# A change to a kernel

A Trainium2 kernel in raw Bass. Each change is traced through the code before it is run; then its result is given, and at the end why.

## The inputs

From the reference program:

~~~python
D_MODEL = 1024
BATCH = 1
SEQ = 1024
DEPTH = 1
DEC_BATCH = 8
DEC_SEQ = 8
PAST_LEN = 4096
PAGE_SIZE = 128
ATTN_HEADS = 4
QK_DIM = 64
V_DIM = 2 * QK_DIM
ATTN_WIDTH = ATTN_HEADS * V_DIM
QK_COLS = ATTN_HEADS * 2 * QK_DIM
ROT_DIM = QK_DIM // 4
ROPE_THETA = 500000.0
Q_BLOCK = 128
RG_WIDTH = D_MODEL - ATTN_WIDTH
RG_BLOCKS = 8
RG_BLOCK_W = RG_WIDTH // RG_BLOCKS
RG_C = 8.0
CONV_WIDTH = 4
MIX_WIDTH = ATTN_WIDTH + RG_WIDTH
IN_WIDTH = 2 * QK_COLS + ATTN_WIDTH + 2 * RG_WIDTH
PEER_HEADS = 8
PEER_KEYS = 128
PEER_EXPERTS = PEER_KEYS * PEER_KEYS
PEER_TOPK = 16
PEER_QHALF = 128
PEER_BLOCK = 128
PLE_DIM = 256
LN_EPS = 1e-5
DEEPNORM_ALPHA = (2.0 * DEPTH) ** 0.25
DEEPNORM_BETA = (8.0 * DEPTH) ** -0.25
kernel_name = 'hybrid_diffattn_rglru_peer_step'
~~~

## The kernel

This version passes the check below. Parts that the changes do not touch are left out, as marked.

~~~python
import math
from collections import namedtuple
from contextlib import ExitStack
import concourse.bass as bass
from concourse import mybir
F32 = mybir.dt.float32
I32 = mybir.dt.int32
U32 = mybir.dt.uint32
ALU = mybir.AluOpType
BF16 = mybir.dt.bfloat16
ACT = mybir.ActivationFunctionType
AX_X = mybir.AxisListType.X
P = 128
D = 1024
KC = D // P
SEQ = 1024
NT = SEQ // P
DB, DS = 8, 8
SR = DB * DS
PAST, PAGE = 4096, 128
NPG = PAST // PAGE
H, QK, VD = 4, 64, 128
AW = H * VD
RW = D - AW
RC = RW // P
# ... lines 26 to 29 left out
PH, PK, TOPK = 8, 128, 16
NGT = 4
NDT = NT - NGT
NR = 3
# ... lines 34 to 44 left out
        self.eng, self.sem, self.n = eng, sem, 0
# ... lines 46 to 54 left out
def rows(dram, start, n):
    return dram[bass.ds(start, n), :]
def head_of(a, h):
    return a["peer_wq"].rearrange("(k p) n -> p k n", p=P)[:, :, 2 * PK * h:2 * PK * (h + 1)]
def program(nc, a, o):
    top = ExitStack()
    def maker(ctx):
        def sb(name, shape, dt=F32):
            return ctx.enter_context(nc.sbuf_tensor(name, shape, dt))
        def ps(name, shape=(P, 512)):
            return ctx.enter_context(nc.psum_tensor(name, list(shape), F32))
        sems = []
        def sem(name):
            sems.append(nc.alloc_semaphore(name=name))
            return sems[-1]
        def give_back():
            if sems:
                nc.clear_and_free_semaphores(sems)
                nc.all_engine_barrier()
        ctx.callback(give_back)
        return sb, ps, sem
    with top:
        sb, _, sem = maker(top)
        ident = sb("ident", [P, P])
        nlam = sb("nlam", [P, 1])
        g_row = sb("g_row", [P, VD])
        smask = sb("smask", [P, DS])
        cbase = sb("cbase", [P, H * DS])
        hmask = sb("hmask", [P, H])
        sel = sb("sel", [P, H * DS])
        qTs = sb("qTs", [P, H, SR])
        kTs = sb("kTs", [P, H, SR])
        mixS = sb("mixS", [P, KC, SR])
        x1_d = nc.dram_tensor("x1_scratch", (SEQ + SR, D), F32, kind="Internal").ap()
        ffn_d = nc.dram_tensor("ffn_scratch", (NGT * P, D), F32, kind="Internal").ap()
# ... lines 90 to 95 stand in the diff
        s_wq = [sem(f"s_wq{n}") for n in range(NR)]
        room = wq[:].rearrange("p k n -> p (k n)")
        kT, qT, v_all, spare = [room[:, n * 4 * D:(n + 1) * 4 * D] for n in range(4)]
        x1Td = kT.rearrange("p (k t) -> p k t", k=KC)
# ... lines 100 to 102 left out
        with ExitStack() as c1:
            sb1, _, _ = maker(c1)
# ... lines 105 to 109 left out
            mixR = sb1("mixR", [P, RC, SEQ])
            with ExitStack() as c2:
                sb2, _, sem2 = maker(c2)
# ... lines 113 to 116 left out
                def load_w_in(sp):
                    sp.dma_start(xrow, rows(a["x_prompt"], 0, P)).then_inc(s_x, 16)
# ... lines 119 to 129 left out
                constants(nc, a, maker, ident, nlam, g_row, causal, smask, cbase, hmask, sel, rgp, hba, sp4, rope,
                          load_w_in)
                projection(nc, a, o, maker, ident, rgp, hba, sp4, rope, qTs, kTs, mixS, mixR, kT, qT, v_all,
                           w_in, s_w, xrow, s_x, spare, load_w_rest)
            mixA = sb1("mixA", [P, H, SEQ])
            sb1, _, sem1 = maker(c1)
            w_out, g1, b1 = sb1("w_out", [P, KC, D]), sb1("g1", [P, D]), sb1("b1", [P, D])
            s_wo = sem1("s_wo")
            zeros = sb1("zeros", [P, 2 * D])
            def load_w_out(sp):
                wv = a["w_out"].rearrange("(k p) n -> p k n", p=P)
                for k in range(KC):
                    sp.dma_start(w_out[:, k, :], wv[:, k, :]).then_inc(s_wo, 16)
                sp.dma_start(g1[:], a["ln1_g"].to_broadcast([P, D])).then_inc(s_wo, 16)
                sp.dma_start(b1[:], a["ln1_b"].to_broadcast([P, D])).then_inc(s_wo, 16)
            def load_wq(sp):
# ... lines 146 to 153 stand in the diff
        lq = sb("lq", [P, 4, QK])
        raw = sb("raw", [8 * RC, P])
        smT = sb("smT", [DS, P])
        w = sb("w", [P, 12, RC])
        e = sb("e", [P, 4])
        bank = ps("c_bank")
        bank2 = ps("c_bank2")
# ... lines 161 to 167 left out
        with nc.Block() as block:
            @block.sync
            def _(sp):
                for n, name in enumerate(("lambda_q1", "lambda_k1", "lambda_q2", "lambda_k2")):
                    sp.dma_start(lq[:, n, :], a[name].to_broadcast([P, QK])).then_inc(s_ld, 16)
                sp.dma_start(g_row[:], a["subln_g"].to_broadcast([P, VD])).then_inc(s_ld, 16)
# ... lines 174 to 183 left out
            def _(pool):
                pool.memset(ident[:], 0.0).then_inc(s_pool, 1)
# ... lines 186 to 188 left out
                pool.affine_select(out=ident[:], in_=ident[:], compare_op=ALU.not_equal, fill=1.0, base=0,
# ... lines 190 to 195 left out
            def _(pe):
                pe.wait_ge(s_pool, 5)
                pe.wait_ge(s_ld, 160)
                pe.transpose(bank[:, 0:8 * RC], raw[:], ident[0:8 * RC, 0:8 * RC]).then_inc(s_pe, 1)
                pe.transpose(bank2[:, 0:DS], smT[:], ident[0:DS, 0:DS]).then_inc(s_pe, 1)
# ... lines 201 to 209 left out
            def _(dve):
# ... lines 211 to 216 left out
                ch.add(dve.tensor_scalar(g_row[:], g_row[:], 1.0 - LAM_INIT, None, ALU.mult))
                dve.wait_ge(s_pe, 2)
                ch.add(dve.tensor_copy(rgp[:], bank[:, 0:8 * RC]))
                ch.add(dve.tensor_copy(smask[:], bank2[:, 0:DS]))
                ch.add(dve.tensor_reduce(sel[:], ident[:].rearrange("p (n j) -> p j n", n=4), AX_X, ALU.add))
# ... lines 222 to 258 left out
def projection(nc, a, o, maker, ident, rgp, hba, sp4, rope, qTs, kTs, mixS, mixR, kT, qT, v_all,
               w_in, s_w, xrow, s_x, spare, ahead):
    with ExitStack() as ctx:
        sb, ps, sem = maker(ctx)
# ... lines 263 to 284 left out
        B = [ps(f"p_bank{n}") for n in range(8)]
        s_rg = sem("s_rg")
        s_zero = sem("s_zero")
        s_st = sem("s_st")
# ... lines 289 to 296 left out
        with nc.Block() as block:
            @block.sync
            def _(sp):
# ... lines 300 to 305 left out
                sp.dma_start(tail[:, 0, :], a["state_conv"]).then_inc(s_st, 16)
                sp.dma_start(tail[0:DB, 1, :], a["state_h"]).then_inc(s_st, 16)
                def out_tile(t, R, kd, vd, v_src, at):
                    sp.wait_ge(s["rope"], t + 1)
                    sp.dma_start(rows(kd, at, R), qk[0:R, AW:2 * AW]).then_inc(s["kout"], 16)
                    sp.wait_ge(s["vev"], t + 1)
                    sp.dma_start(rows(vd, at, R), v_src).then_inc(s["vout"], 16)
                def prompt_tile(t):
                    sp.wait_ge(s["xps"], 2 * t + 2)
                    sp.dma_start(xrow[:], rows(xrow_d[0], t * P + P, P)).then_inc(s["x"], 16)
# ... lines 316 to 341 left out
            def _(pe):
# ... lines 343 to 352 left out
                def rg_gates(t, R):
# ... lines 354 to 357 left out
                    for m, (bank, done) in enumerate(((Rb, "r"), (Ib, "i"))):
# ... lines 359 to 361 left out
                        last.then_inc(s[done], 1)
                def channel_major(t, R, bank, col, done):
# ... lines 364 to 367 left out
                    last.then_inc(s[done], 1)
                def token_major(R, bank, col, done):
# ... lines 370 to 372 left out
                    last.then_inc(s[done], 1)
                def tile(t, R, before):
# ... lines 375 to 395 left out
                    for bank, at, done in ((B[5], 0, "qTp"), (B[6], AW, "kTp")):
# ... lines 397 to 399 left out
                        last.then_inc(s[done], 1)
# ... lines 401 to 416 left out
                pe.wait_ge(s_st, 32)
# ... lines 418 to 432 left out
            def _(act):
# ... lines 434 to 438 left out
                def rg_tail(t, R, L, dec_t):
                    G = R // L
# ... lines 441 to 506 left out
            def _(dve):
# ... lines 508 to 513 left out
                def rg_tail(t, R, L, dec_t, inp_t, hb_t, y_dst):
                    G = R // L
# ... lines 516 to 543 left out
                def conv(t, R, L, xr_t, carry):
                    G = R // L
# ... lines 546 to 583 left out
                def prompt_y(t):
                    return lambda c: mixR[:, c, bass.ds(t * P, P)].rearrange("p (g l) -> p g l", g=1)
# ... lines 586 to 615 left out
                rg_tail(NT, SR, DS, decs, inps, hbs,
                        lambda c: mixS[:, RC + c, :].rearrange("p (g l) -> p g l", g=DB))
                dve.wait_ge(s["hT"], 2)
                for c in range(RC):
                    ch.add(dve.tensor_copy(cst[:, c, :].rearrange("p (g j) -> p g j", g=DB),
# ... lines 621 to 627 stand in the diff
        qz = sb("qz", [P, NQ, 2, P])
        pm = [spare[:, n * 2 * SEQ:(n + 1) * 2 * SEQ].rearrange("p (m t) -> p m t", m=2) for n in range(2)]
        squares = [sb(f"squares{n}", [P, VD]) for n in range(2)]
# ... lines 631 to 634 left out
        mx = sb("mx", [P, NT, 2])
        nb = sb("nb", [P, NT, 2])
        z = sb("z", [P, NT, 2])
        rz = sb("rz", [P, NT, 2])
        ss = sb("ss", [P, 3, H * NT])
        res = [sb(f"res{n}", [P, D]) for n in range(2)]
        S = [ps(f"a_s{m}", (P, 2 * 512)) for m in range(2)]
        TB = [ps(f"a_t{n}") for n in range(2)]
        OB = [ps(f"a_o{n}") for n in range(2)]
        B = [[S[n][:, 512 * h:512 * h + 512] for h in range(2)] for n in range(2)]
        XB = OB
        ln = LayerNorm(sb, sem, "ln1", g1, b1)
        s_res = [sem(f"s_m_res{n}") for n in range(2)]
        s_st = [sem(f"s_m_st{n}") for n in range(2)]
        sx = {n: sem("s_m_" + n) for n in ("mm", "sum", "x1", "ch", "xt", "xe")}
        TILES = list(range(NGT, NT)) + list(range(NGT))
# ... lines 651 to 657 left out
        def wait(eng, sm, value):
            if not isinstance(value, int) or value > 0:
                eng.wait_ge(sm, value)
# ... lines 661 to 668 left out
        with nc.Block() as block:
            @block.sync
            def _(sp):
                def load(g):
                    sp.dma_start(res[g % 2][:], rows(a["x_prompt"], TILES[g] * P, P)).then_inc(s_res[g % 2], 16)
                ahead(sp)
                sp.wait_ge(s["zero"], 2)
                for g in gate_d:
                    flat = g.rearrange("(p e) t -> p (e t)", p=P)
                    for n in range(0, PK * P, 2 * D):
# ... lines 679 to 691 stand in the diff
            def _(pool):
                def take(hd, i):
                    for m in range(2):
# ... lines 695 to 713 left out
            def _(pe):
                def scores(hd, i):
                    G = hd * NT + i
                    pe.wait_ge(s["qh"], G + 1)
                    for m in range(2):
                        wait(pe, s["exp"], 2 * G - 1 + m if not (isinstance(hd, int) and hd + i == 0) else 0)
                        for c in range(0, (i + 1) * P, 512):
                            n = min(512, (i + 1) * P - c)
                            pe.matmul(S[m][:, c:c + n], qz[:, i % NQ, m, :],
# ... lines 723 to 726 left out
                        pe.matmul(S[m][:, i * P:i * P + P], ident16[:], causal16[:], start=False,
                                  stop=True).then_inc(s["s"], 1)
                def turn(hd, k):
                    pe.wait_ge(s["w"], hd * NT + k + 1)
                    for g, js in enumerate(blocks(k)):
                        wait(pe, s["te"], hd * NG + (groups[k - 1] if k else 0))
                        for j in js:
                            last = pe.transpose(TB[g][:, (j - 4 * g) * P:(j - 4 * g) * P + P],
                                                w[k % 2][:, j * P:j * P + P], ident[:])
# ... lines 736 to 747 left out
                def heads_turn(g):
                    wait(pe, s["ote"], g - 1)
                    pe.wait_ge(s["on"], g + 1)
                    for hd in range(H):
                        last = pe.transpose(TB[g % 2][:, hd * P:hd * P + P], oh[:, hd * NT + TILES[g], :], ident[:])
                    last.then_inc(s["ot"], 1)
                def half_mix(g, h, src, k0):
                    T = TILES[g]
                    for k in range(H):
                        last = pe.matmul(B[g % 2][h], src[:, k, T * P:T * P + P],
                                         w_out[:, k0 + k, h * 512:h * 512 + 512],
                                         start=(k0 > 0 and k == 0), stop=(k0 == 0 and k == H - 1))
                    return last
                def x1_turn(g):
                    pe.wait_ge(sx["x1"], g + 1)
                    wait(pe, sx["xe"], 2 * g)
                    for h in range(2):
                        for c in range(4):
                            k = 4 * h + c
                            last = pe.transpose(XB[h][:, c * P:c * P + P], res[g % 2][:, k * P:k * P + P], ident[:])
                        last.then_inc(sx["xt"], 1)
                walk(pe, steps)
                pe.wait_ge(s_wo, 16 * (KC + 2))
                pe.wait_ge(s["exp"], 2 * H * NT)
                for h in range(2):
                    half_mix(0, h, mixR, H)
                for g in range(4):
                    heads_turn(g)
                    if g % 2:
                        half_mix(1, g // 2, mixR, H)
                for g in range(NT):
                    wait(pe, sx["sum"], g - 1)
                    if g > 1:
                        for h in range(2):
                            half_mix(g, h, mixR, H)
                    pe.wait_ge(s["ote"], g + 1)
                    for h in range(2):
                        last = half_mix(g, h, mixA, 0)
                        if h == 1:
                            last.then_inc(sx["mm"], 1)
                        if g == 0:
                            for n in range(4 + 2 * h, 6 + 2 * h):
# ... lines 790 to 795 stand in the diff
                    G = hd * NT + i
                    wait(act, s["w"], G - 1)
                    for m in range(2):
                        act.wait_ge(s["nb"], 2 * G + m + 1)
                        act.activation(pm[i % 2][:, m, 0:(i + 1) * P], S[m][:, 0:(i + 1) * P], ACT.Exp,
# ... lines 801 to 823 left out
                for g in range(NT):
                    T = TILES[g]
# ... lines 826 to 828 left out
                def x1_turned(g):
                    for h in range(2):
                        act.wait_ge(sx["xt"], 2 * g + h + 1)
                        act.activation(x1Td[:, 4 * h:4 * h + 4, g * P:g * P + P],
                                       XB[h][:].rearrange("p (c t) -> p c t", c=4), ACT.Copy).then_inc(sx["xe"], 1)
                for g in range(NT):
                    if 0 <= g - 1 < NDT:
# ... lines 836 to 838 left out
            def _(dve):
                ch = Chain(dve, s["ch"])
                def maxima(hd, i):
                    for m in range(2):
                        dve.wait_ge(s["s"], 2 * (hd * NT + i) + m + 1)
                        ch.add(dve.tensor_reduce(mx[:, i, m:m + 1], S[m][:, 0:(i + 1) * P], AX_X, ALU.max))
# ... lines 845 to 864 left out
                dve.tensor_copy(ident16[:], ident[:]).then_inc(s["m16"], 1)
# ... lines 866 to 879 left out
                for T in TILES:
                    for n in range(T, H * NT, NT):
                        last = dve.scalar_tensor_tensor(out=oh[:, n, :], in0=oh[:, n, :], scalar=ss[:, 0, n:n + 1],
                                                        in1=g_row[:], op0=ALU.mult, op1=ALU.mult)
                    last.then_inc(s["on"], 1)
                chx = Chain(dve, sx["ch"])
                dve.wait_ge(s_wo, 16 * (KC + 2))
                for g in range(NT):
                    n = g % 2
                    dve.wait_ge(s_res[n], 16 * (g // 2 + 1))
                    dve.wait_ge(sx["mm"], g + 1)
                    for h in range(2):
                        part = res[n][:, h * 512:h * 512 + 512]
# ... lines 893 to 896 left out
                    last.then_inc(sx["sum"], 1)
                    dve.wait_ge(sx["sum"], g + 1)
                    ln.run(dve, chx, g, P, res[n]).then_inc(sx["x1"], 1)
# ... lines 900 to 933 left out
def mix_matmul(pe, banks, mc, w_out, R):
    for h in range(2):
        for k in range(KC):
# ... lines 937 to 943 stand in the diff
    NCH = PK
    NGR = NCH // 4
    UN, NOH, NPB, NRX = 4, 2, 4, 2
    NC = 4 * TOPK + (TOPK - 4) * 4
    NBAT = 2 * PH
    GP = 4
    NG = NPG // GP
    KEYS = PAST + DS
# ... lines 952 to 954 left out
    with ExitStack() as ctx:
        sb, ps, sem = maker(ctx)
# ... lines 957 to 984 left out
        first, first2 = sb("first", [P, TOPK]), sb("first2", [P, TOPK])
        idx_all = sb("idx_all", [P, NGT + 1, PH, TOPK], I32)
        gt_all = sb("gt_all", [P, NGT + 1, PH, TOPK])
# ... lines 988 to 994 stand in the diff
        ident2 = sb("ident2", [P, SR])
        pcol = sb("pcol", [P, 1])
        idf = sb("idf", [P, UN, TOPK])
        slot_of = sb("slot_of", [P, NSC, PH, TOPK], I32)
# ... lines 999 to 1008 left out
        gd = carve([P, NDT, PH, TOPK])
        i12d = [carve([P, NDT, PH, TOPK]) for n in range(2)]
# ... lines 1011 to 1013 left out
        x1Td = wq[:].rearrange("p k n -> p (k n)")[:, 0:4 * D].rearrange("p (k t) -> p k t", k=KC)
        carve = carver(wq[:].rearrange("p k n -> p (k n)")[:, 4 * D + NR * KC * 2 * PK:])
        S = carve([P, KEYS])
        x1T = [x1Td, v_flat[:, 0:4 * D].rearrange("p (k t) -> p k t", k=KC)]
# ... lines 1018 to 1031 left out
        def work(e):
            return LATE if e == NBAT else WORK[e % 2]
# ... lines 1034 to 1049 left out
        w_out = w_room.rearrange("p (k n) -> p k n", k=KC)
        x1S = w_room[:, 0:KC * SR].rearrange("p (k t) -> p k t", k=KC)
        ln = LayerNorm(sb, sem, "ln1s", xb[0], u[2])
        room = wq[:].rearrange("p k n -> p (k n)")
# ... lines 1054 to 1057 left out
        G = [room([P, NDT, 4, P]) for n in range(2)]
        gA = [room([P, DT]) for n in range(2)]
        Vd = [w_room[:, n * D:(n + 1) * D] for n in range(NVD)]
        acc = k_room[:, 0:NDT * D].rearrange("p (m d) -> p m d", m=NDT)
        WT = [e_room[:, n * 4 * DT:(n + 1) * 4 * DT].rearrange("p (c t) -> p c t", c=4) for n in range(2)]
        wg = wq[:, :, 0:D]
        wp = wq[:, 0:2, D:2 * D]
        gb, b2, g2 = [wq[:, n, D:2 * D] for n in (2, 4, 7)]
        carve = carver(wq[:, 6, D:2 * D])
        pr, prT = [carve([P, PLE]) for n in range(3)], carve([P, PLE // P, P])
        x2 = [w_room[:, n * D:(n + 1) * D] for n in (0, 2, 4)]
        f = [w_room[:, n * D:(n + 1) * D] for n in (1, 3, 5)]
        x2T = [e_room[:, n * D:(n + 1) * D].rearrange("p (k t) -> p k t", k=KC) for n in range(2)]
        ln2 = LayerNorm(sb, sem, "ln2", g2, b2)
        B = [ps(f"e_b{n}") for n in range(8)]
        ACC, QB, TB, KB, SB_, OB = B[0:2], B[2], B[3], B[4:6], B[6], B[7]
        HOT = [B[3], B[7]]
        TQ, AQ, OQ = B[2:4], B[4:6], (B[0:2], B[6:8])
        s_u = [sem(f"s_u{n}") for n in range(NU)]
        s_v = [sem(f"s_v{n}") for n in range(NV)]
        s_ud = [sem(f"s_ud{n}") for n in range(NUD)]
        s_vd = [sem(f"s_vd{n}") for n in range(NVD)]
# ... lines 1080 to 1083 left out
        ringS = [(ring[(PH + h) % NR], s_wq[(PH + h) % NR], 16 * ((PH + h) // NR + 1)) for h in range(NR)]
        ringX = [v_flat[:, n * 2 * D:(n + 1) * 2 * D].rearrange("p (k c) -> p k c", k=KC) for n in range(NRX)]
        ringS += [(ringX[n], s_wx[n], 16) for n in range(NRX)]
        ringS += [(room, done, count + 16) for room, done, count in ringS[:PH - NR - NRX]]
# ... lines 1088 to 1094 left out
        s_st = [sem(f"s_st{n}") for n in range(3)]
        names = ("kr", "kt", "kte", "zero", "const", "xt", "xTa", "xTd", "q", "qe", "qs", "sc", "sce", "rk",
                 "tk", "dts", "ex", "pt", "pgfree", "ktp", "ktpe", "S", "Se", "qst", "sn", "mx", "sx", "cj",
                 "wt", "wte", "wn", "wne", "vn", "O", "Oe", "ch", "tick", "atick", "ptick", "stick",
                 "fs", "wo", "mm", "sum", "nsq", "nsd", "on", "ot", "x1", "xg", "xst", "xs", "gb", "w2", "x2",
# ... lines 1100 to 1103 left out
        def wait(eng, sm, value):
            if value > 0:
                eng.wait_ge(sm, value)
        def turned(bank, R):
            return bank[:].rearrange("p (c t) -> p c t", c=4)[:, :, 0:R]
        def load_xn(eng, n):
            eng.dma_start(xn[n], rows(x1_d, n * P, P)).then_inc(s_xn[n], 16)
        def x_turn_pe(pe, n):
# ... lines 1112 to 1115 left out
            for r, (bank, done) in enumerate(((B[2], "xTa"), (B[3], "xTd"))):
                wait(pe, s[done], n)
                for c in range(4):
                    k = 4 * r + c
                    last = pe.transpose(bank[:, c * P:c * P + P], xn[n][:, k * P:k * P + P], ident[:])
# ... lines 1121 to 1127 left out
        def keys_pe(pe, t):
# ... lines 1129 to 1131 left out
            for c in range(4):
                m = 4 * t + c
                last = pe.transpose(B[2 + t % 2][:, c * P:c * P + P], v[6 + m // 8][:, (m % 8) * P:(m % 8) * P + P], ident[:])
# ... lines 1135 to 1139 left out
        def q_pe(pe, e, y):
            m, k = y // KC, y % KC
            h, group = BATCH[e]
            if y == 0:
                pe.wait_ge(s_wq[h % NR], 16 * (h // NR + 1))
# ... lines 1145 to 1148 left out
                wait(pe, s["qe"], 2 * (e - 1) + m + 1)
            last = pe.matmul(B[m][:], ring[h % NR][:, k, m * P:m * P + P], x1T[group][:, k, :],
                             start=(k == 0), stop=(k == KC - 1))
# ... lines 1152 to 1158 stand in the diff
            b = h // UN
            room, done, count = ringS[h]
            if h == 0 and m == 0:
                pe.wait_ge(s["xSa"], 1)
                pe.wait_ge(s["xSd"], 1)
            if m == 0:
                pe.wait_ge(done, count)
            if h % UN == 0 and m == 0:
                pe.wait_ge(s["qe"], 2 * (NBAT - 1) + b + 1)
# ... lines 1168 to 1173 left out
        def sample_q_act(act, b):
            act.wait_ge(s["qs"], UN * (b + 1))
            act.wait_ge(s["sc"], 2 * (NBAT - 2) + 2)
            act.activation(qTt[NBAT % 2][:, b, :], B[b][:], ACT.Copy).then_inc(s["qe"], 1)
        def score_pe(pe, e, r):
# ... lines 1179 to 1184 left out
            for n in range(2):
                i = 2 * r + n
                for m in range(2):
                    at = (2 * n + m) * PK
                    if e < NBAT:
# ... lines 1190 to 1311 left out
        LATE_G = NG + NPB
# ... lines 1313 to 1315 left out
        def page_free(sp, at, n):
            i, r = at // TURNS, at % TURNS
            if r < NG:
                sp.wait_ge(s["ktp"], i * NPG + r * GP + n + 1)
            elif n == 0:
                G = r if r < LATE_G else r + 1
                sp.wait_ge(s["pgfree"], i * NG + G - NG + 1)
        def pages(sp, i, between):
            for G in range(2 * NG):
                between(G)
                at = turn_of(i, G)
                dst, done = (late_pages, s_late) if G == LATE_G else (pg[at % NPB], s_pg[at % NPB])
                src = a["cache_k"] if G < NG else a["cache_v"]
                if G == NG:
                    wait(sp, s["O"], i)
                    sp.dma_start(vnew[:], rows(o["v_sample"], i * DS, DS)).then_inc(s["vn"], 16)
                if G == LATE_G:
                    sp.wait_ge(s["S"], i * (NG + 1) + NG)
                for n in range(GP):
# ... lines 1335 to 1338 left out
                    sp.dma_start(dst[:, n, :], src[bass.ds(page * PAGE, PAGE), :]).then_inc(done, 16)
# ... lines 1340 to 1346 left out
        def queries_act(act, i):
            act.wait_ge(s["S"], i * (NG + 1))
# ... lines 1349 to 1354 left out
            act.activation(kst, kTs[:, :, bass.ds(i * DS, DS)], ACT.Copy).then_inc(s["qst"], 1)
        def page_turn_pe(pe, i, g, n):
            src = page_group(pe, i, g)
            c = g * GP + n
            wait(pe, s["ktpe"], i * NPG + max(c - 1, 0))
# ... lines 1360 to 1362 left out
        def page_turn_act(act, i, g, n):
            c = g * GP + n
            if n == 0:
                act.wait_ge(s["S"], i * (NG + 1) + g)
                if g == 0 and i:
                    act.wait_ge(s["pgfree"], (i - 1) * NG + NPB + 1)
            act.wait_ge(s["ktp"], i * NPG + c + 1)
            act.activation(kTp[:, :, n * P:n * P + P], KB[c % 2][:].rearrange("p (h t) -> p h t", h=H),
                           ACT.Copy).then_inc(s["ktpe"], 1)
        def scores_pe(pe, i, g):
            pe.wait_ge(s["ktpe"], i * NPG + (g + 1) * GP)
# ... lines 1374 to 1379 left out
            last.then_inc(s["S"], 1)
        def scores_act(act, i, g):
            if g == 0:
                act.wait_ge(s["O"], i)
            act.wait_ge(s["S"], i * (NG + 1) + g + 1)
            act.activation(S[:, g * GP * P:(g + 1) * GP * P], SB_[:], ACT.Copy).then_inc(s["Se"], 1)
        def new_keys_pe(pe, i):
# ... lines 1387 to 1390 left out
            last.then_inc(s["S"], 1)
        def new_keys_dve(dve, i):
            dve.wait_ge(s["S"], i * (NG + 1) + NG + 1)
            dve.tensor_tensor(S[:, PAST:KEYS], SB_[:, 0:DS], smask[:], ALU.add).then_inc(s["sn"], 1)
        def softmax_dve(dve, ch, i, part):
            if part == 0:
                dve.wait_ge(s["Se"], i * NG + NG)
                dve.wait_ge(s["sn"], i + 1)
                ch.add(dve.tensor_reduce(sm[:, 0:1], S, AX_X, ALU.max))
                ch.sync()
                dve.tensor_scalar(sm[:, 1:2], sm[:, 0:1], -QK ** -0.5, None, ALU.mult).then_inc(s["mx"], 1)
            else:
                dve.wait_ge(s["sx"], i + 1)
                ch.add(dve.reciprocal(sm[:, 3:4], sm[:, 2:3]))
                ch.sync()
                dve.tensor_scalar(cj[:], cbase[:], sm[:, 3:4], None, ALU.mult).then_inc(s["cj"], 1)
        def softmax_act(act, i):
            act.wait_ge(s["mx"], i + 1)
            act.activation(S, S, ACT.Exp, bias=sm[:, 1:2], scale=QK ** -0.5,
                           accum_out=sm[:, 2:3]).then_inc(s["sx"], 1)
        def weights_pe(pe, i, g):
            if g == 0:
                pe.wait_ge(s["cj"], i + 1)
                pe.wait_ge(s["ktpe"], i * NPG + NPG)
                pe.sem_inc(s["tick"], 1)
                pe.matmul(SB_[0:DS, 0:H * DS], S[:, PAST:KEYS], cj[:], start=True, stop=True).then_inc(s["wn"], 1)
            pe.wait_ge(s["wte"], i * NG + g)
            pe.sem_inc(s["tick"], 1)
            for n in range(GP):
                c = (g * GP + n) * P
                last = pe.matmul(KB[0][:, n * H * DS:(n + 1) * H * DS], S[:, c:c + P], cj[:], start=True, stop=True)
# ... lines 1422 to 1445 left out
        def heads_dve(dve, ch, i):
# ... lines 1447 to 1449 left out
            ch.add(dve.tensor_scalar(om, head(0), hmask[:, 0:1], None, ALU.mult))
            for h in range(1, H):
                ch.sync()
                last = dve.scalar_tensor_tensor(out=om, in0=head(h), scalar=hmask[:, h:h + 1], in1=om,
# ... lines 1454 to 1465 left out
        Q_FIRST = 0
        FOLD, O_NORM, O_TURN, O_MIX, S_TURN = MIXED + 1, MIXED + 2, MIXED + 3, MIXED + 6, MIXED + 8
# ... lines 1468 to 1477 left out
        QE = sum(len(qs) for x, qs in QUAD_AT.items() if x <= FOLD)
        MADE_AT = {x: [q + 2 for q in qs if q + 2 < NQUAD] for x, qs in QUAD_AT.items()}
        MADE_AT[SPLIT + 1] = [0, 1]
# ... lines 1481 to 1490 stand in the diff
                if y % KC == KC - 1:
                    Q_DONE[e, y // KC] = x
                step += 1
# ... lines 1494 to 1508 stand in the diff
                    slot, used = first_slot, 0.0
                while used + 1.3 * len(MADE_AT.get(slot, ())) >= 2.5 or (slot < MIXED and slot % SEQ_SLOTS in (16, 17)):
                    slot, used = slot + 1, max(0.0, used - 2.9)
# ... lines 1512 to 1552 left out
        def scatter_pool(pool, h):
            pool.wait_ge(s["tk"], DENSE_AT[h] + 1)
            if h == 0:
                pool.wait_ge(s_gz, 16 * NSC * PK * P // (2 * D))
            for j in range(TOPK):
                for m in range(NSC):
                    if j == 0:
                        wait(pool, s_gs[m], 16 * TOPK * h)
                    pool.indirect_dma_start(gate_d[m].rearrange("e (t o) -> (e t) o", o=1),
                                            bass.IndirectOffsetOnAxis(ap=slot_of[:, m, h, j:j + 1], axis=0),
                                            gd[:, m, h, j:j + 1], None, compute_op=ALU.add).then_inc(s_gs[m], 16)
        def split_pe(pe):
            pe.wait_ge(s["tk"], DENSE_AT[PH - 1] + 1)
            pe.wait_ge(s["xTd"], UN)
            for n, src in enumerate((i12d[0][:, NSC, :, :], i12d[1][:, NSC, :, :], gd[:, NSC, :, :])):
                last = pe.transpose(B[3][:, n * P:n * P + P], src.rearrange("p h k -> p (h k)"), ident[:])
# ... lines 1569 to 1613 left out
        def quad_act(act, q):
# ... lines 1615 to 1620 left out
            if n == GB // 4 - 1:
                act.wait_ge(s["ge"], q + 1)
                act.dma_start(rows(hot_d, b * PK, PK), gst).then_inc(s_gst, 16)
# ... lines 1624 to 1629 left out
        def norm_dve(dve, ch):
# ... lines 1631 to 1645 left out
            dve.tensor_tensor(oS, oS, g_row[0:H * DS].unsqueeze(1).to_broadcast(wide), ALU.mult).then_inc(s["on"], 1)
# ... lines 1647 to 1654 left out
        def mix_turn_dve(dve):
            dve.wait_ge(s["ot"], 1)
            dve.tensor_copy(mixS[:, 0:H, :].rearrange("p h (b q) -> p h b q", b=DB),
                            SB_[:, 0:DB * H * DS].rearrange("p (b h q) -> p h b q", b=DB, h=H)).then_inc(s["sum"], 1)
        def mix_pe(pe):
            pe.wait_ge(s["sum"], 1)
            pe.wait_ge(s["wo"], 16 * KC)
            mix_matmul(pe, KB, mixS, w_out, SR).then_inc(s["mm"], 1)
# ... lines 1663 to 1685 left out
        def first_pe(pe, x):
# ... lines 1687 to 1701 left out
            step = {FOLD: fold_pe, O_TURN: mix_turn_pe, O_MIX: mix_pe, S_TURN: sample_turn_pe}.get(x)
# ... lines 1703 to 1706 left out
        def refill(act, f):
            act.dma_start(ring[f % NR], head_of(a, (f + NR) % PH)).then_inc(s_wq[f % NR], 16)
        def first_act(act, x):
# ... lines 1710 to 1724 left out
            if S_Q <= x < S_Q + PH - NR - NRX:
                act.wait_ge(s["qs"], x - S_Q + 1)
                room, done, _ = ringS[x - S_Q]
                act.dma_start(room, head_of(a, NR + NRX + x - S_Q)).then_inc(done, 16)
# ... lines 1729 to 1736 left out
            step = {O_NORM: norm_act, O_MIX + 1: lambda act: ln.deviation(act, 0, SR), S_TURN: sample_turn_act}.get(x)
# ... lines 1738 to 1773 left out
        def load_v(sp, c):
            wait(sp, s["dO"], 2 * NDT * (c // 4 - 1))
# ... lines 1776 to 1813 left out
        def dense_gate_dve(dve, c):
            n = c // 4
            if c % 4 == 0:
                dve.wait_ge(s_g[n % 2], 16 * NDT * (n // 2 + 1))
                wait(dve, s["dO"], 2 * NDT * (n - 1))
# ... lines 1819 to 1839 left out
        def dense_add_dve(dve, n, m):
            i = n * NDT + m
            for b in range(2):
                dve.wait_ge(s["dO"], 2 * i + b + 1)
                wait(dve, s["dadd"], 2 * (i - NDT) + b + 1)
                part = acc[:, m, b * 512:b * 512 + 512]
                if i == 0 and b == 0:
                    dve.wait_ge(s["tk"], NBAT + 1)
# ... lines 1848 to 1885 left out
        def gather_pool(pool, x):
            if x < NPOS:
# ... lines 1888 to 1890 left out
                if x == NGT * PH * TOPK:
                    pool.wait_ge(s["tk"], NBAT + 1)
# ... lines 1893 to 1915 left out
        def gates_dve(dve, k):
            t, h = gather_tile(k)
            if k == NGT * PH:
                dve.wait_ge(s["tk"], NBAT + 1)
# ... lines 1920 to 1936 left out
        def load_x(sp, t):
            wait(sp, s["ufree"], TOPK * PH * (t - 1))
            if t < NGT:
                sp.dma_start(xb[t % 2][:], rows(x1_d, t * P, P)).then_inc(s_xb[t % 2], 16)
            else:
                for h in range(2):
                    sp.dma_start(xb[t % 2][h * SR:(h + 1) * SR, :], rows(x1_d, SEQ, SR)).then_inc(s_xb[t % 2], 16)
        def store_f(sp, t):
            sp.wait_ge(s["vfree"], TOPK * PH * (t + 1))
            sp.dma_start(rows(ffn_d, t * P, P), facc[t % 2][:]).then_inc(s_fst[t % 2], 16)
# ... lines 1947 to 1955 left out
        def out_load(sp, q):
# ... lines 1957 to 1960 left out
            sp.dma_start(row(q)[0:R, :], rows(x1_d, T * P, R)).then_inc(s_in[n], 16)
            if T < NGT - 1:
                sp.wait_ge(s_fst[T % 2], 16 * (T // 2 + 1))
                if q > 2:
                    sp.wait_ge(s_st[n], 16 * (q // 3))
                sp.dma_start(f[n][0:R, :], rows(ffn_d, T * P, R)).then_inc(s_in[n], 16)
        def out_load_p(sp, q):
# ... lines 1968 to 1972 left out
            sp.dma_start(pr[n][0:R, :], rows(src, at, R)).then_inc(s_pr[n], 16)
        def out_store(sp, q):
# ... lines 1975 to 1978 left out
            sp.dma_start(rows(dst, at, R), f[n][0:R, :]).then_inc(s_st[n], 16)
        def loaded(q):
            return sum(32 if ORDER[p] < NGT - 1 else 16 for p in range(q % 3, q + 1, 3) if p)
        def out_turn_pe(pe, q):
            R = rows_at(q)
            if q == 0:
                pe.wait_ge(s["dTe"], 2 * NCH)
                pe.wait_ge(s["dO"], 2 * NDT * (NGR - 1))
# ... lines 1987 to 1993 left out
        def out_turn_act(act, q):
            R = rows_at(q)
            if q == 0:
                act.wait_ge(s["dO"], 2 * NDT * (NGR - 1))
# ... lines 1998 to 2001 left out
        def out_turn_p_pe(pe, q):
            R, n = rows_at(q), q % 3
            if q == 0:
                pe.wait_ge(s["dadd"], 2 * NGR * NDT)
# ... lines 2006 to 2059 left out
        def out_norm_dve(dve, ch, q):
# ... lines 2061 to 2064 left out
            elif T < NT:
                dve.wait_ge(s["dadd"], 2 * NGR * NDT)
# ... lines 2067 to 2077 left out
        def out_bias_dve(dve, q, h):
# ... lines 2079 to 2084 left out
            if h == 0:
                wait(dve, s_st[n], 16 * (q // 3))
# ... lines 2087 to 2099 left out
                                     op0=ALU.mult, op1=ALU.add).then_inc(s["y"], 1)
        with nc.Block() as block:
            @block.sync
            def _(sp):
                def rows_between(G):
                    if G == 1:
                        kv = a["peer_keys"].rearrange("(g q p) d -> g p q d", q=8, p=P)
                        for g in range(2):
                            sp.dma_start(v[6 + g].rearrange("p (q d) -> p q d", q=8), kv[g]).then_inc(s["kr"], 16)
                        for n in range(2):
                            load_xn(sp, n)
# ... lines 2111 to 2118 stand in the diff
                sp.dma_start(x1n[0:SR, :], a["x_sample"]).then_inc(s["x1"], 16)
                sp.dma_start(ln.g[0:SR, :], a["ln1_g"].to_broadcast([SR, D])).then_inc(s["xg"], 16)
                sp.dma_start(ln.b[0:SR, :], a["ln1_b"].to_broadcast([SR, D])).then_inc(s["xg"], 16)
                wv = a["w_out"].rearrange("(k p) n -> p k n", p=P)
                for k in range(KC):
                    if k == 6:
                        sp.wait_ge(s["ot"], 1)
                    sp.dma_start(w_out[:, k, :], wv[:, k, :]).then_inc(s["wo"], 16)
                sp.wait_ge(s["xst"], 1)
                sp.dma_start(rows(x1_d, SEQ, SR), x1n[0:SR, :]).then_inc(s["xs"], 16)
# ... lines 2129 to 2134 left out
                for c in range(4):
                    load_v(sp, c)
                load_x(sp, 1)
                load_g(sp, 0)
            @block.gpsimd
            def _(pool):
                pool.memset(qst, 0.0)
                pool.iota(iota[:], pattern=[[1, PK]], base=0, channel_multiplier=0,
                          allow_small_or_imprecise_dtypes=True).then_inc(s["zero"], 1)
                pool.iota(pcol[:], pattern=[[0, 1]], base=0, channel_multiplier=1,
                          allow_small_or_imprecise_dtypes=True).then_inc(s["zero"], 1)
                for h in range(PH):
# ... lines 2147 to 2157 left out
            def _(dve):
                ch = Chain(dve, s["ch"])
                dve.wait_ge(s["zero"], 2)
                ch.add(dve.tensor_tensor(ident2[:], ident[:, 0:SR], ident[:, SR:P], ALU.add))
# ... lines 2162 to 2172 left out
        with nc.Block() as block:
            @block.sync
            def _(sp):
                for x in range(NCH):
                    slot_sp(sp, x)
                    if x == 16:
                        sp.wait_ge(s["tk"], NBAT + 1)
# ... lines 2180 to 2185 left out
                sp.wait_ge(s["dO"], 2 * NDT * (NGR - 1))
# ... lines 2187 to 2197 left out
                sp.wait_ge(s["dO"], 2 * NDT * NGR)
# ... lines 2199 to 2205 left out
                for n in range(3):
                    sp.wait_ge(s_st[n], 16 * len(range(n, NQ, 3)))
# ... lines 2208 to 2351 left out
~~~

## The check

Each version is built for the chip and then run in the instruction-level simulator with its race detector on. The run must end, and the outputs must be finite and agree with the reference within bounds. A version can fail by a data race, a semaphore race, a deadlock, NaN or inf, wrong values, a read of memory that it has not written, or a refusal by the build. The simulator fills memory that was never written with NaN and refuses most reads of bytes that still belong to an earlier tile.

## Change 1, to the kernel above

~~~diff
--- before.py
+++ after.py
@@ -90,6 +90,8 @@
         gate_d = [nc.dram_tensor(f"gate_scratch{n}", (PK * PK, P), F32, kind="Internal").ap() for n in range(NSC)]
         hot_d = nc.dram_tensor("gate_hot", (P // GB * PK, PK * GB), F32, kind="Internal").ap()
         s_gz = sem("s_gz")
+        pt = sb("pt", [1, DB * PAST // PAGE], I32)
+        s_pt, s_x1st = sem("s_pt"), sem("s_x1st")
         wq = sb("wq", [P, KC, 2 * PH * PK])
         ring = [wq[:].rearrange("p k n -> p (k n)")[:, 4 * D + n * KC * 2 * PK:4 * D + (n + 1) * KC * 2 * PK]
                 .rearrange("p (k c) -> p k c", k=KC) for n in range(NR)]
@@ -146,8 +148,9 @@
                 for h in range(NR):
                     sp.dma_start(ring[h], head_of(a, h)).then_inc(s_wq[h], 16)
             prompt_attention_mix(nc, a, maker, ident, nlam, g_row, causal, kT, qT, v_all, mixA, spare, load_w_out, zeros,
-                                 gate_d, s_gz, mixR, x1_d, w_out, g1, b1, s_wo, load_wq, x1Td)
-        peer(nc, a, o, maker, ident, cbase, smask, hmask, sel, g_row, qTs, kTs, mixS, x1_d, ffn_d, gate_d, hot_d, s_gz, wq, ring, s_wq)
+                                 gate_d, s_gz, mixR, x1_d, w_out, g1, b1, s_wo, load_wq, x1Td, ring, s_wq, pt, s_pt, s_x1st)
+        peer(nc, a, o, maker, ident, cbase, smask, hmask, sel, g_row, qTs, kTs, mixS, x1_d, ffn_d, gate_d, hot_d, s_gz, wq, ring, s_wq, pt, s_pt,
+             s_x1st)
 def constants(nc, a, maker, ident, nlam, g_row, causal, smask, cbase, hmask, sel, rgp, hba, sp4, rope, ahead):
     with ExitStack() as ctx:
         sb, ps, sem = maker(ctx)
@@ -621,7 +624,7 @@
                                            xrs[:, c, :, DS:DS + CW - 1]))
                 dve.tensor_copy(hst[:], hbs[:, :, :, DS:DS + 1].rearrange("p c g o -> p c (g o)")).then_inc(s["stc"], 1)
 def prompt_attention_mix(nc, a, maker, ident, nlam, g_row, causal, kT, qT, v_all, mixA, spare, ahead, zeros, gate_d, s_gz,
-                         mixR, x1_d, w_out, g1, b1, s_wo, load_wq, x1Td):
+                         mixR, x1_d, w_out, g1, b1, s_wo, load_wq, x1Td, ring, s_wq, pt, s_pt, s_x1st):
     with ExitStack() as ctx:
         sb, ps, sem = maker(ctx)
         NQ = 4
@@ -679,13 +682,15 @@
                         sp.dma_start(flat[:, n:n + 2 * D], zeros[:]).then_inc(s_gz, 16)
                 for g in range(2):
                     load(g)
+                sp.dma_start(pt[:], a["page_table"]).then_inc(s_pt, 16)
                 sp.wait_ge(s["o"], H * NT)
                 load_wq(sp)
                 for g in range(NT):
                     sp.wait_ge(sx["x1"], g + 1)
-                    sp.dma_start(rows(x1_d, TILES[g] * P, P), res[g % 2][:]).then_inc(s_st[g % 2], 16)
-                    sp.wait_ge(s_st[g % 2], 16 * (g // 2 + 1))
+                    done = s_st[g % 2] if g + 2 < NT else s_x1st
+                    sp.dma_start(rows(x1_d, TILES[g] * P, P), res[g % 2][:]).then_inc(done, 16)
                     if g + 2 < NT:
+                        sp.wait_ge(done, 16 * (g // 2 + 1))
                         sp.wait_ge(sx["xt"], 2 * min(g + 1, NDT))
                         load(g + 2)
             @block.gpsimd
@@ -790,6 +795,13 @@
                                 heads_turn(n)
                     if 0 <= g - 1 < NDT:
                         x1_turn(g - 1)
+                pe.wait_ge(sx["sum"], NT - 1)
+                pe.wait_ge(sx["xe"], 2 * NDT)
+                pe.wait_ge(s_wq[0], 16)
+                for m in range(2):
+                    for k in range(KC):
+                        pe.matmul(B[0][m], ring[0][:, k, m * P:m * P + P], x1Td[:, k, :],
+                                  start=(k == 0), stop=(k == KC - 1))
             @block.scalar
             def _(act):
                 def exps(hd, i):
@@ -937,7 +949,7 @@
             last = pe.matmul(banks[h][0:R, :], mc[:, k, 0:R], w_out[:, k, h * 512:h * 512 + 512],
                              start=(k == 0), stop=(k == KC - 1))
     return last
-def peer(nc, a, o, maker, ident, cbase, smask, hmask, sel, g_row, qTs, kTs, mixS, x1_d, ffn_d, gate_d, hot_d, s_gz, wq, ring, s_wq):
+def peer(nc, a, o, maker, ident, cbase, smask, hmask, sel, g_row, qTs, kTs, mixS, x1_d, ffn_d, gate_d, hot_d, s_gz, wq, ring, s_wq, pt, s_pt, s_x1st):
     NU, NV, NUD, NVD = 4, 8, 3, 8
     LAG, WEIGH = 7, 5
     DT = NDT * P
@@ -988,7 +1000,6 @@
         act16 = [sb(f"act{n}", [P, TOPK]) for n in range(2)]
         gi = [sb(f"gi{n}", [P, TOPK]) for n in range(2)]
         w16 = [sb(f"w16{n}", [P, TOPK]) for n in range(2)]
-        pt = sb("pt", [1, DB * NPG], I32)
         sm = sb("sm", [P, 4])
         cj = sb("cj", [P, H * DS])
         rs = sb("rs", [H * DS, 3, DB])
@@ -1152,7 +1163,7 @@
             if k == KC - 1:
                 last.then_inc(s["q"], 1)
         def q_act(act, e, m):
-            act.wait_ge(s["q"], 2 * e + m + 1)
+            wait(act, s["q"], 2 * (e - 1) + m + 1)
             wait(act, s["sc"], 2 * (e - 2) + 2)
             act.activation(qTt[e % 2][:, m, :], B[m][:], ACT.Copy).then_inc(s["qe"], 1)
         def sample_q_pe(pe, h, m):
@@ -1481,10 +1492,11 @@
         S_Q = S_TURN + 1
         S_SCORE = S_Q + 9
         Q_AT, Q_DONE = {}, {}
-        x, step = Q_FIRST, 0
+        Q_DONE[0, 0] = Q_DONE[0, 1] = 0
+        x, step = Q_FIRST, 2 * KC
         while step < NBAT * 2 * KC:
             c = x % SEQ_SLOTS
-            n = 8 if x < 2 else 0 if x < 8 else 3 if 16 <= c < 20 else 0 if c % 8 == 7 or c in (3, 11, 27) else 1
+            n = 2 if x < 5 else 0 if x < 8 else 3 if 16 <= c < 20 else 0 if c % 8 == 7 or c in (3, 11, 27) else 1
             for _ in range(min(n, NBAT * 2 * KC - step)):
                 e, y = step // (2 * KC), step % (2 * KC)
                 Q_AT.setdefault(x, []).append((e, y))
@@ -1494,15 +1506,15 @@
             x += 1
         Q_OUT, SCORE_AT, SCORED_AT, RANK, EXP_AT = {}, {}, {}, {}, {}
         for (e, m), x in Q_DONE.items():
-            Q_OUT[x + 1] = (e, m)
+            Q_OUT[x + 1 if e else m] = (e, m)
         for e in range(NBAT + 1):
             for r in range(2):
-                x = Q_DONE[e, 1] + 2 + 2 * r if e < NBAT else S_SCORE + r
+                x = (Q_DONE[e, 1] + 2 + 2 * r if e else 4 + r) if e < NBAT else S_SCORE + r
                 SCORE_AT[x], SCORED_AT[x + 1] = (e, r), (e, r)
         COST = {"top": 1.6, "pairs": 2.0, "best": 1.5, "place": 1.7, "index": 3.7, "gate": 1.4}
         slot, used = 0, 0.0
         for e in range(NBAT):
-            ready = Q_DONE[e, 1] + 4
+            ready = Q_DONE[e, 1] + 4 if e else 5
             for name, n in RANK_STEPS:
                 first_slot = ready + (2 if name == "top" and n >= 4 else 0)
                 if slot < first_slot:
@@ -2111,8 +2123,7 @@
                     if G == 2:
                         for n in range(2, UN):
                             load_xn(sp, n)
-                sp.dma_start(pt[:], a["page_table"]).then_inc(s["pt"], 16)
-                sp.wait_ge(s["pt"], 16)
+                sp.wait_ge(s_pt, 16)
                 for i in range(DB):
                     pages(sp, i, rows_between if i == 0 else lambda G: None)
                 sp.wait_ge(s["O"], DB)
~~~

### Trace

1. Hunks in order.
- Top scope: `pt` [1, 256] I32 and semaphores `s_pt`, `s_x1st` are created.
- Call sites: `ring`, `s_wq`, `pt`, `s_pt`, `s_x1st` are passed to `prompt_attention_mix`; `pt`, `s_pt`, `s_x1st` to `peer`.
- Attention, SP: the page table load moves here, on `s_pt`. The last two x1 stores count on `s_x1st`, and the wait after each store now sits inside `if g + 2 < NT`.
- Attention, PE: 16 matmuls are added at the tail, from `ring[0]` and `x1Td` into `B[0][0]` and `B[0][1]`.
- Peer: the signature changes, and the local `pt` goes.
- `q_act`: the wait on `s["q"]` drops by 2.
- Schedule: batch 0 counts as done at slot 0; `Q_AT`, `Q_OUT`, `SCORE_AT` and `ready` change.
- Peer, SP: the `pt` load is removed, and the wait is on `s_pt`.

2. Page table. Is `pt` filled before SP reads it? One load increments `s_pt` by 16, and peer has `sp.wait_ge(s_pt, 16)` before the `pages` loop. The size 8 * 4096 // 128 = 256 matches DB * NPG = 8 * 32. Both names live in the top scope, so the load may cross the block boundary. In the attention phase `pt` costs 1 KiB per partition; that phase's total cannot be formed from the printed lines. Closed.

3. Added matmuls, operands. `B[0][m]` is `S[0][:, 512m:512m+512]`, one fp32 bank each. `x1Td[:, k, :]` has 4 * 1024 / 8 = 512 columns and the stationary slice has 128. A 512-column fp32 output fits one bank, as the Trainium skill's PSUM page asks. `start` falls on k = 0 and `stop` on k = 7, and each group has a bank of its own.

4. Added matmuls, ordering. Does bank `B[0]` still have a reader? Tile g uses `B[g % 2]`, so the last user of `B[0]` is g = 6. DVE increments `sx["sum"]` after the two halves of tile 6, making it 7, and PE waits for NT - 1 = 7. Tile 7 uses `B[1]`, which lies in `S[1]`. `x1Td` is written by `x1_turned(g)` for g = 0..3, two `xe` increments each, 8 in all; the wait is 2 * NDT = 8. `ring[0]` arrives through `load_wq` on `s_wq[0]`, and the wait is 16. All three inputs are guarded.

5. Handing the banks to peer. `a_s0` is the first PSUM tensor of the attention phase and takes two banks; `e_b0` and `e_b1` are the first two in `peer`. They coincide if allocation runs in order from the start of PSUM. The matmuls carry no increment, so the end of the block must order them before `q_act(0, m)`. The older code leans on the same boundary: `x1_turned(3)` brings `xe` to 8, while PE's old waits on `xe` in the printed lines stop at 2 * 3 = 6, and peer then reads `x1Td`. A boundary that lets the engines finish covers matmuls too.

6. Counts of `s["q"]`. Batch 0 no longer increments it. Batch e, half m is then increment 2(e - 1) + m + 1, as `q_act` now waits. For e = 0 the values are -1 and 0, and `wait` skips both. For e = 1 they are 1 and 2; for e = 15, 29 and 30. Any other wait on `s["q"]` would lie in left-out lines. `s["qe"]` still gets two increments per batch, so `sample_q_pe` and `q_pe` keep their numbers.

7. Schedule. Step starts at 16, so e = 1 takes two steps in each of slots 0..4, 10 in all. Its m = 0 half ends at slot 3, giving `Q_OUT[4] = (1, 0)`. The remaining six come at slots 8, 9, 10, 12, 13, 14, giving `Q_OUT[15] = (1, 1)`. Batch 0 takes `Q_OUT[0]` and `Q_OUT[1]`, with no collision. Its scores sit at slots 4 and 5 and `SCORED_AT` at 5 and 6; ranking is ready at 5. Does e = 1 overwrite bank 0 early? `q_pe` waits `qe >= 2 * 0 + m + 1`, which is `q_act(0, m)`. Closed. `BATCH` is left out; batch 0 being head 0 on the dense group is not visible.

8. Last x1 stores. For g = 0..5, `done = s_st[g % 2]`, and SP waits 16, 16, 32, 32, 48, 48 before reloading `res[g % 2]`. For g = 6 and 7, `done = s_x1st`, which reaches 32 when both stores land. The old wait ran for every g; now none follows these two. Which instruction waits on `s_x1st`? It is passed into `peer`, but no added line there waits on it. The name is new in this diff, so no unchanged left-out line can hold it either. `s_x1st` is incremented and never waited on.

9. Who depends on those stores? `TILES` is 4, 5, 6, 7, 0, 1, 2, 3, so g = 6 and 7 write rows of tiles 2 and 3 of `x1_d`. In peer, `rows_between(2)` calls `load_xn(sp, n)` for n = 2, 3, which reads `rows(x1_d, n * P, P)`: exactly tiles 2 and 3. The load is a DMA on SP, like the store. Does the shared queue order them? The Trainium skill's DMA page says a DMA that reads what an earlier one wrote may see stale data even on the same engine and queue; only the completion semaphore orders them.

10. Can the block boundary or another wait stand in? The page loads between them have their own semaphores, and SP waits on none of these before it loads tiles 2 and 3. An engine boundary covers the issuing of these SP stores, not their landing: the skill's DMA page puts completion in the semaphore increments the DMA engines post. There may be a second exposure. The stores read `res[0]` and `res[1]`, which belong to the attention scope and are given back at its end; peer's tensors may take those bytes while the stores still read them.

11. Weighing. The matmul tail, the `s["q"]` numbers, the slot table and the page table hold on the printed lines. The x1 stores of tiles 2 and 3 have lost their only wait, and the DRAM rows are then read with no wait between that covers the stores. A race detector needs no unlucky timing for that, so a data race is expected ahead of wrong values. What could spare it is a boundary or queue treated as ordering these stores and loads, which no rule supports.

Verdict before the run: it fails with a data race (chance of passing: 8 in 100).

### Result

The version read memory that it had not written, or went out of bounds.

~~~text
RuntimeError: Attempt to read data for psum tensor e_b0 (id: 17) accessed memory that's potentially conflicting with
  - a_s0 (line 65, 
~~~

## Why change 1 failed

Another version passed the same check. Against the failing version:

~~~diff
--- before.py
+++ after.py
@@ -147,10 +147,12 @@
             def load_wq(sp):
                 for h in range(NR):
                     sp.dma_start(ring[h], head_of(a, h)).then_inc(s_wq[h], 16)
+            q_banks = maker(top)[1]("q_banks", (P, 2 * 512))
             prompt_attention_mix(nc, a, maker, ident, nlam, g_row, causal, kT, qT, v_all, mixA, spare, load_w_out, zeros,
-                                 gate_d, s_gz, mixR, x1_d, w_out, g1, b1, s_wo, load_wq, x1Td, ring, s_wq, pt, s_pt, s_x1st)
+                                 gate_d, s_gz, mixR, x1_d, w_out, g1, b1, s_wo, load_wq, x1Td, ring, s_wq, pt, s_pt, s_x1st,
+                                 q_banks)
         peer(nc, a, o, maker, ident, cbase, smask, hmask, sel, g_row, qTs, kTs, mixS, x1_d, ffn_d, gate_d, hot_d, s_gz, wq, ring, s_wq, pt, s_pt,
-             s_x1st)
+             s_x1st, q_banks)
 def constants(nc, a, maker, ident, nlam, g_row, causal, smask, cbase, hmask, sel, rgp, hba, sp4, rope, ahead):
     with ExitStack() as ctx:
         sb, ps, sem = maker(ctx)
@@ -624,7 +626,7 @@
                                            xrs[:, c, :, DS:DS + CW - 1]))
                 dve.tensor_copy(hst[:], hbs[:, :, :, DS:DS + 1].rearrange("p c g o -> p c (g o)")).then_inc(s["stc"], 1)
 def prompt_attention_mix(nc, a, maker, ident, nlam, g_row, causal, kT, qT, v_all, mixA, spare, ahead, zeros, gate_d, s_gz,
-                         mixR, x1_d, w_out, g1, b1, s_wo, load_wq, x1Td, ring, s_wq, pt, s_pt, s_x1st):
+                         mixR, x1_d, w_out, g1, b1, s_wo, load_wq, x1Td, ring, s_wq, pt, s_pt, s_x1st, q_banks):
     with ExitStack() as ctx:
         sb, ps, sem = maker(ctx)
         NQ = 4
@@ -641,7 +643,7 @@
         rz = sb("rz", [P, NT, 2])
         ss = sb("ss", [P, 3, H * NT])
         res = [sb(f"res{n}", [P, D]) for n in range(2)]
-        S = [ps(f"a_s{m}", (P, 2 * 512)) for m in range(2)]
+        S = [q_banks, ps("a_s1", (P, 2 * 512))]
         TB = [ps(f"a_t{n}") for n in range(2)]
         OB = [ps(f"a_o{n}") for n in range(2)]
         B = [[S[n][:, 512 * h:512 * h + 512] for h in range(2)] for n in range(2)]
@@ -949,7 +951,8 @@
             last = pe.matmul(banks[h][0:R, :], mc[:, k, 0:R], w_out[:, k, h * 512:h * 512 + 512],
                              start=(k == 0), stop=(k == KC - 1))
     return last
-def peer(nc, a, o, maker, ident, cbase, smask, hmask, sel, g_row, qTs, kTs, mixS, x1_d, ffn_d, gate_d, hot_d, s_gz, wq, ring, s_wq, pt, s_pt, s_x1st):
+def peer(nc, a, o, maker, ident, cbase, smask, hmask, sel, g_row, qTs, kTs, mixS, x1_d, ffn_d, gate_d, hot_d, s_gz, wq, ring, s_wq, pt, s_pt, s_x1st,
+         q_banks):
     NU, NV, NUD, NVD = 4, 8, 3, 8
     LAG, WEIGH = 7, 5
     DT = NDT * P
@@ -1080,7 +1083,7 @@
         f = [w_room[:, n * D:(n + 1) * D] for n in (1, 3, 5)]
         x2T = [e_room[:, n * D:(n + 1) * D].rearrange("p (k t) -> p k t", k=KC) for n in range(2)]
         ln2 = LayerNorm(sb, sem, "ln2", g2, b2)
-        B = [ps(f"e_b{n}") for n in range(8)]
+        B = [q_banks[:, 512 * n:512 * n + 512] for n in range(2)] + [ps(f"e_b{n}") for n in range(2, 8)]
         ACC, QB, TB, KB, SB_, OB = B[0:2], B[2], B[3], B[4:6], B[6], B[7]
         HOT = [B[3], B[7]]
         TQ, AQ, OQ = B[2:4], B[4:6], (B[0:2], B[6:8])
@@ -2115,6 +2118,7 @@
             def _(sp):
                 def rows_between(G):
                     if G == 1:
+                        sp.wait_ge(s_x1st, 32)
                         kv = a["peer_keys"].rearrange("(g q p) d -> g p q d", q=8, p=P)
                         for g in range(2):
                             sp.dma_start(v[6 + g].rearrange("p (q d) -> p q d", q=8), kv[g]).then_inc(s["kr"], 16)
@@ -2149,6 +2153,7 @@
                 load_g(sp, 0)
             @block.gpsimd
             def _(pool):
+                pool.wait_ge(s_x1st, 32)
                 pool.memset(qst, 0.0)
                 pool.iota(iota[:], pattern=[[1, PK]], base=0, channel_multiplier=0,
                           allow_small_or_imprecise_dtypes=True).then_inc(s["zero"], 1)
~~~

The reported fault is a PSUM read under a name nothing had written. The added tail matmuls write `B[0][m]`, a view of `S[0]`, the tensor `a_s0` of the attention scope. In `peer`, `B = [ps(f"e_b{n}") for n in range(8)]` makes new tensors. Batch 0 no longer gets its `q_pe` steps (`step` starts at `2 * KC`), and `wait(act, s["q"], 2 * (e - 1) + m + 1)` is skipped at -1 and 0, so `q_act(0, 0)` reads `e_b0` first. Those bytes still belong to `a_s0`, the pair the message names.

The deciding rule, from the check and the message: the simulator refuses most reads of bytes that still belong to an earlier tile, whatever values they hold.

`q_banks`, allocated once at the top and used as `S[0]` and as peer's `B[0:2]`, removes this. It is a cure: the handover no longer rests on two allocations coinciding. As placed here, the message shows the tensors overlap, and the Trainium skill says nothing resets PSUM data, so a chip would likely read the right values: checker only (not run). In the kernel before change 1, `q_pe` wrote `e_b0` first and `q_act` waited on `s["q"]`.

The trace in hindsight. Step 5 was at the place and closed it wrongly: "They coincide if allocation runs in order from the start of PSUM." It tested address and order, not the owner of the bytes. Its comparison with `x1Td` fails, because `x1Td` is a view of `wq`, a top-scope tensor that lives through both phases, while `a_s0` ends with `ExitStack` and `e_b0` is new. `ps(f"e_b{n}")`, the removed batch 0 steps and the stated refusal of an earlier tile's bytes showed the fault before the run. Step 11 repeated the error by declaring that "the matmul tail" holds. Its verdict therefore named the wrong failure: the run ended on the refused read of `e_b0`, not on a data race.

Steps 8 to 10 name a second fault: `s_x1st` is never waited on. The code and the Trainium skill's DMA rule support it, and the passing version closes it with `sp.wait_ge(s_x1st, 32)` and `pool.wait_ge(s_x1st, 32)`. The failing run stopped with a different error, so a race from it is not run, and it could harm a chip. The counts in steps 4, 6 and 7 hold on recount.

To carry over. When a change hands a result from one scope to the next through PSUM, check that the first read uses the same tensor as the write; equal addresses under a new tensor name do not satisfy the simulator.
